# A change to a kernel

A Trainium2 kernel in raw Bass. Each change is traced through the code before it is run; then its result is given, and at the end why.

## The inputs

From the reference program:

~~~python
D_MODEL = 2048
BATCH = 1
SEQ = 256
DEPTH = 1
MIX_WIDTH = D_MODEL
GDN_WIDTH = MIX_WIDTH // 2
GDN_HEAD_DIM = 128
GDN_HEADS = GDN_WIDTH // GDN_HEAD_DIM
GDN_CHUNK = 64
CONV_WIDTH = 4
RG_WIDTH = MIX_WIDTH - GDN_WIDTH
RG_BLOCKS = 8
RG_BLOCK_DIM = RG_WIDTH // RG_BLOCKS
LRU_C = 8.0
N_GROUPS = 4
EXPERTS_PER_GROUP = 8
N_EXPERTS = N_GROUPS * EXPERTS_PER_GROUP
TOP_K = 2
EXPERT_FF = D_MODEL // 4
NORM_EPS = 1e-6
IN_COLS = 4 * GDN_WIDTH + 2 * GDN_HEADS + 2 * RG_WIDTH
kernel_name = "hymba_gdn_rglru_hmoe_block"
~~~

The reference program's inputs, by name, type and shape:

~~~text
x: float32 [1, 256, 2048]
norm_mix_w: float32 [1, 2048]
w_in: float32 [1, 2048, 6160]
gdn_conv_w: float32 [1, 4, 3072]
gdn_a_log: float32 [1, 8]
gdn_dt_bias: float32 [1, 8]
gdn_norm_w: float32 [1, 128]
rg_conv_w: float32 [1, 4, 1024]
rg_conv_b: float32 [1, 1024]
rg_w_rgate: float32 [1, 8, 128, 128]
rg_b_rgate: float32 [1, 1024]
rg_w_igate: float32 [1, 8, 128, 128]
rg_b_igate: float32 [1, 1024]
rg_lambda: float32 [1, 1024]
rg_norm_w: float32 [1, 1024]
w_out: float32 [1, 2048, 2048]
norm_ffn_w: float32 [1, 2048]
router_w_group: float32 [1, 2048, 4]
router_b_group: float32 [1, 4]
router_w_expert: float32 [1, 2048, 32]
router_b_expert: float32 [1, 32]
expert_w1: float32 [1, 32, 2048, 512]
expert_w3: float32 [1, 32, 2048, 512]
expert_w2: float32 [1, 32, 512, 2048]
norm_final_w: float32 [2048]
~~~

## The kernel

This version passes the check below. Parts that the changes do not touch are left out, as marked.

~~~python
from contextlib import ExitStack
import numpy as np
import concourse.bass as bass
from concourse import mybir
F32 = mybir.dt.float32
F32R = mybir.dt.float32r
I32 = mybir.dt.int32
BF16 = mybir.dt.bfloat16
U32 = mybir.dt.uint32
ALU = mybir.AluOpType
ACT = mybir.ActivationFunctionType
AX = mybir.AxisListType
P = 128
D = 2048
T = 256
NT = T // P
KD = D // P
NH = 8
HD = 128
TAPS = 4
GW = NH * HD
NG = 4
EG = 8
NE = NG * EG
FF = 512
FC = FF // P
SLOTS = 64
PIECE = 2048
RING = 3
COMB = (6, 7, 0, 1)
WOUT = [(n, c) for n in range(4) for c in (0, 2)] + [(n, c) for n in range(4) for c in (1, 3)]
LEVELS = 7
EPS = 1e-6
QSCALE = float(HD) ** -0.5
GELU_C = 0.044715
GELU_S = 0.7978845608028654
HD2 = D // 2
NP = NE // 2
QUAD = 4
NQUAD = NE // QUAD
C_ID = 0
C_BIG = C_ID + P
C_LV = C_BIG + P
C_TRI = C_LV + LEVELS * P
C_ONE = C_TRI + P
C_IO = C_ONE + P
C_GRP = C_IO + SLOTS
C_SEL = C_GRP + NE
C_END = C_SEL + 16
Q_CONV = 0
Q_RGC = 12
Q_CB = 16
Q_BR = 17
Q_BI = 18
Q_LAM = 19
Q_RGN = 20
Q_NG = 21
Q_OFF = 23
Q_BETA = 24
NQ = 26
# ... lines 61 to 74 left out
class Link:
    def __init__(self, eng, sem):
        self.eng, self.sem, self.base, self.n = eng, sem, 0, 0
    def __call__(self, ins):
        ins.then_inc(self.sem, 1)
        self.n += 1
        self.eng.wait_ge(self.sem, self.base + self.n)
        return ins
    def enter(self, turn, per):
        if not isinstance(self.base, int) or self.n:
            self.start = self.base + self.n
        else:
            self.start = self.base
        self.base, self.n, self.per = self.start + turn * per, 0, per
    def leave(self, turns):
        assert self.n == self.per, f"{self.sem} per body: {self.n}, not {self.per}"
        self.base, self.n = self.start + turns * self.per, 0
PER_DVE = 21
def build(nc, ins, out, slots=SLOTS):
# ... lines 94 to 96 left out
    with ExitStack() as ctx:
        def sb(name, shape, dt=F32):
            return ctx.enter_context(nc.sbuf_tensor(name, shape, dt))
        def sem(name):
            return ctx.enter_context(nc.semaphore(name))
        bank = [ctx.enter_context(nc.psum_tensor(f"bank{i}", [P, 512], F32)) for i in range(8)]
        with ExitStack() as rounded:
            def sbr(name, shape):
                return rounded.enter_context(nc.sbuf_tensor(name, shape, F32R))
            parts = sbr("act_parts", [P, 2, KD, T])
            wparts = sbr("w_parts", [P, RING, 2, PIECE])
            sbr("ew5_r", [P, 4096])
# ... lines 109 to 121 left out
        class Region:
            def __init__(self, ap, size):
                self.ap, self.size, self.at = ap, size, 0
            def take(self, *dims):
                n = int(np.prod(dims))
                a = self.ap[:, self.at:self.at + n]
                self.at += n
                assert self.at <= self.size, (self.at, self.size)
                if len(dims) == 1:
                    return a
                names = "abcd"[:len(dims)]
                return a.rearrange(f"p ({' '.join(names)}) -> p {' '.join(names)}", **dict(zip(names, dims)))
        raw = fw[:, 0:RING * PIECE].rearrange("p (s n) -> p s n", s=RING)
        R1 = Region(ew[:, 5, :], 4096)
        R1b = Region(hT[:, :, :].rearrange("p a b -> p (a b)"), 4096)
        R2 = Region(ye[:, :, :].rearrange("p a b -> p (a b)"), 2048)
        R3 = Region(misc[:, :], 2688)
        cq = R1.take(3, T)
        th = R1.take(3, T)
        A = R1.take(2, 3, P)
        Dk = R1.take(3, P)
        vt = R1.take(NT, P)
        yv = R1.take(3, P)
        sq = R1.take(2, T)
        atm = R1b.take(LEVELS, NT, P)
        tt = R1b.take(2, NT, P)
        pm = R1b.take(NT, P)
        on = R1b.take(NT, P)
        dg = R1b.take(NT, P)
        sqy = R1b.take(T)
        yb = R1b.take(T)
        xc = R2.take(T)
        gg = R2.take(T)
        sz = R2.take(T)
        zr = R2.take(T)
        lru = R3.take(6, T)
        thz = R3.take(T)
        xr = R3.take(T)
        gl2 = R3.take(T)
        rgw = R3.take(2, P)
        prm = sb("prm", [P, NQ, NH])
        pc = sb("pc", [P, NQ])
        ph = sb("ph", [P, NQ])
        gnw = sb("gnw", [P, 1])
        mixw = sb("mixw", [P, KD])
        ffnw = sb("ffnw", [P, KD])
        sums = sb("sums", [P, NT, 4])
        k1 = sb("k1", [P, NT])
        wk = sb("wk", [P, NT])
        cqc = sb("cqc", [P, NT])
# ... lines 172 to 228 left out
        R5.take(NT, 2, 3 * SLOTS)
        R5r = Region(parts[:, 0].rearrange("p a b -> p (a b)"), 4096)
        R5r.at = R5.at - NT * 2 * 3 * SLOTS
        pickr = R5r.take(NT, 2, 3 * SLOTS)
# ... lines 233 to 257 left out
        s_xss = sem("s_xss")
        s_xh = sem("s_xh")
        s_xT = sem("s_xT")
        s_hT = sem("s_hT")
        s_hTa = sem("s_hTa")
        s_ba = sem("s_ba")
        s_bath = sem("s_bath")
        s_barow = sem("s_barow")
        s_lex = sem("s_lex")
        s_par = sem("s_par")
        s_alog = sem("s_alog")
        s_tokT = sem("s_tokT")
        s_prm = sem("s_prm")
        s_proj = sem("s_proj")
        s_conv = sem("s_conv")
        s_th = sem("s_th")
        s_silu = sem("s_silu")
        s_evac = sem("s_evac")
        s_rx = sem("s_rx")
        s_gsq = sem("s_gsq")
        s_gv = sem("s_gv")
        s_gth = sem("s_gth")
        s_gate = sem("s_gate")
        s_sel = sem("s_sel")
        s_gb = sem("s_gb")
        s_rgmm = sem("s_rgmm")
        s_ri = sem("s_ri")
        s_la = sem("s_la")
        s_a = sem("s_a")
        s_m2 = sem("s_m2")
        s_mu = sem("s_mu")
        s_y = sem("s_y")
        s_kk = sem("s_kk")
        s_sq2 = sem("s_sq2")
        s_ssm = sem("s_ssm")
        s_vT = sem("s_vT")
        s_vt = sem("s_vt")
# ... lines 295 to 375 left out
        BLOCK_COL = [0, GW, 2 * GW, 3 * GW, 4 * GW + 2 * NH, 5 * GW + 2 * NH]
# ... lines 377 to 379 left out
        CAP = slots
        @block.sync
        def _(sp):
# ... lines 383 to 400 left out
            def slot_free(g):
                sp.wait_ge(s_restD, g - RING + 1)
            def load_block(h, b):
                sp.dma_start(raw[:, b % RING].rearrange("p (k n) -> p k n", k=KD),
                             w_in_v[:, :, bass.ds(h * P + BLOCK_COL[b], P)]).then_inc(s_win[b % RING], 16)
            def load_rg(h):
                sp.dma_start(rgw[:, 0, :], rg_w_rgate[0, h]).then_inc(s_rgw, 16)
                sp.dma_start(rgw[:, 1, :], rg_w_igate[0, h]).then_inc(s_rgw, 16)
# ... lines 409 to 431 left out
            def load_expert(e, piece):
                half, which = piece // 2, piece % 2
                if piece < 4:
                    src = (expert_w1, expert_w3)[which][0, e].rearrange("(p c k) n -> p c (k n)", p=P, c=2)[:, half]
                else:
                    src = expert_w2[0, e].rearrange("(p c k) n -> p c (k n)", p=P, c=2)[:, which]
                sp.dma_start(ewp[piece], src).then_inc(s_ew[piece], 16)
            sp.wait_ge(s_mixL, 3)
            sp.wait_ge(s_mixLP, 2)
# ... lines 441 to 464 left out
        def _(pe):
            def mm(o, l, r, start, stop):
                return nc.tensor.matmul(o, l, r, start=start, stop=stop, skip_group_check=True)
            def tr(o, i, n=P):
                return nc.tensor.transpose(o, i, ident[0:n, 0:n])
# ... lines 470 to 475 left out
                    pe.wait_ge(s_xh, NT)
                if k2 >= 4:
                    pe.wait_ge(s_hT if k2 % 2 == 0 else s_hTa, (k2 - 4) // 2 + 1)
                for k in range(2):
                    for t in range(NT):
                        l = tr(bank[k2 % 4][:, (k * NT + t) * P:(k * NT + t + 1) * P],
                               xn[:, t, (2 * k2 + k) * P:(2 * k2 + k + 1) * P])
                l.then_inc(s_xT, 1)
            pe.wait_ge(s_hT, 4)
            pe.wait_ge(s_hTa, 4)
            pe.wait_ge(s_wba, 16)
            for k in range(KD):
                l = mm(bank[4][0:16, 0:T], wba[:, k, :], hT[:, k, :], k == 0, k == KD - 1)
            l.then_inc(s_ba, 1)
            def wait_piece(g):
                pe.wait_ge(s_restD, g + 1)
            def project(h):
                for b in range(6):
                    o = bank[b % 2][:, 0:T]
                    wait_piece(h * 6 + b)
                    if b >= 2 or not isinstance(h, int):
                        pe.wait_ge(s_evac, h * 6 + b - 1)
                    w = wparts[:, b % RING].rearrange("p a (k n) -> p a k n", k=KD)
                    for k in range(KD):
                        mm(o, w[:, 0, k, :], parts[:, 0, k, :], k == 0, False)
                        mm(o, w[:, 0, k, :], parts[:, 1, k, :], False, False)
                        l = mm(o, w[:, 1, k, :], parts[:, 0, k, :], False, k == KD - 1)
                        if k == KD - 1:
                            l.then_inc(s_proj, 1)
                        yield
            def keys(h):
                pe.wait_ge(s_silu, h * 3 + 2)
                mm(bank[5][:, :], cq[:, 1, 0:P], cq[:, 0:2, :].rearrange("p b i -> p (b i)"), True, True)
                mm(bank[4][:, 0:T], cq[:, 1, P:T], cq[:, 0:2, P:T], True, True).then_inc(s_kk, 1)
                pe.wait_ge(s_sq2, h + 1)
                for b in (1, 0):
                    for t in range(NT):
                        c = T + (1 - b) * NT + t
                        l = mm(bank[4][:, c:c + 1], sq[:, b, t * P:(t + 1) * P], ones[:, 0:1], True, True)
                l.then_inc(s_ssm, 1)
            def values(h):
                pe.wait_ge(s_aq, h + 1)
                pe.wait_ge(s_silu, h * 3 + 3)
                for t in range(NT):
                    l = tr(bank[5][:, t * P:(t + 1) * P], cq[:, 2, t * P:(t + 1) * P])
                l.then_inc(s_vT, 1)
            def gates(h):
                pe.wait_ge(s_rgw, h * 32 + 32)
                pe.wait_ge(s_rx, h + 1)
                pe.wait_ge(s_D, h + 1)
                mm(bank[6][:, 0:T], rgw[:, 0, :], xc, True, True)
                mm(bank[6][:, T:], rgw[:, 1, :], xc, True, True).then_inc(s_rgmm, 1)
            def decay_rows(h):
                pe.wait_ge(s_sel, h + 1)
                mm(bank[6][:, 0:3 * P], cst[0:16, C_ONE:C_ONE + P], rsel[:, :, :].rearrange("p a b -> p (a b)"),
                   True, False)
                mm(bank[6][:, 0:P], idb[:, :], bigm[:, :], False, False)
                mm(bank[6][:, 2 * P:3 * P], idb[:, :], bigm[:, :], False, True).then_inc(s_gb, 1)
            def norms(h):
                pe.wait_ge(s_on, h + 1)
                for t in range(NT):
                    l = tr(bank[7][:, T + t * P:T + (t + 1) * P], on[:, t, :])
                l.then_inc(s_oT, 1)
                pe.wait_ge(s_dg, h + 1)
                mm(bank[6][:, 0:T], ones, dg.rearrange("p t i -> p (t i)"), True, True).then_inc(s_rb, 1)
            def heads(h, fill, last_done, nxt):
                fill(6)
                for lv in range(1, LEVELS):
                    pe.wait_ge(s_atm, h * (LEVELS - 1) + lv)
                    pe.wait_ge(s_T, h * (LEVELS - 1) + lv)
                    for t in range(NT):
                        l = mm(bank[3][:, T + t * P:T + (t + 1) * P], atm[:, lv, t, :], tt[:, 0, t, :], True, True)
                    l.then_inc(s_P, 1)
                    fill(4)
                    pe.wait_ge(s_Pc, h * (LEVELS - 1) + lv)
                    if lv < LEVELS - 1:
                        pe.wait_ge(s_X, h * (LEVELS - 1) + lv)
                        for t in range(NT):
                            l = mm(bank[2][:, t * P:(t + 1) * P], tt[:, 1, t, :], pm[:, t, :], True, True)
                    if lv >= LEVELS - 2:
                        for t in range(NT):
                            l = mm(bank[2][:, T + t * P:T + (t + 1) * P], pm[:, t, :], tt[:, 1, t, :], True, True)
                    l.then_inc(s_U, 1)
                    fill(5)
                    if lv == 2:
                        values(h)
                    if lv == 3 and last_done:
                        pe.wait_ge(s_ri, h * 2 + 2)
                        norms(h - 1)
                    if lv == 5:
                        if last_done:
                            pe.wait_ge(s_mix, h * 2)
                        if nxt is not None:
                            decay_rows(nxt)
                pe.wait_ge(s_X, h * (LEVELS - 1) + LEVELS - 1)
                pe.wait_ge(s_vt, h + 1)
                mm(bank[5][:, 0:P], tt[:, 1, 0, :], vt[:, 0, :], True, True).then_inc(s_y0m, 1)
                fill(4)
                pe.wait_ge(s_y0, h + 1)
                mm(bank[5][:, P:2 * P], A[:, 1, 1, :], yv[:, 0, :], True, True).then_inc(s_r1m, 1)
                pe.wait_ge(s_w, h + 1)
                mm(bank[7][:, 0:P], A[:, 0, 0, :], yv[:, 0, :], True, True)
                mm(bank[7][:, P:T], A[:, 0, 1, :], yv[:, 0, :], False, False)
                fill(4)
                pe.wait_ge(s_r1, h + 1)
                mm(bank[5][:, 2 * P:3 * P], tt[:, 1, 1, :], yv[:, 1, :], True, True).then_inc(s_y1m, 1)
                fill(4)
                pe.wait_ge(s_y1, h + 1)
                mm(bank[7][:, P:T], A[:, 0, 2, :], yv[:, 2, :], False, True).then_inc(s_o, 1)
                fill(8)
            def square_sums(h):
                pe.wait_ge(s_sqy, h + 1)
                for t in range(NT):
                    l = mm(bank[4][:, T + 4 + t:T + 5 + t], sqy[:, t * P:(t + 1) * P], ones[:, 0:1], True, True)
                l.then_inc(s_ssy, 1)
# ... lines 591 to 602 left out
            decay_rows(0)
            gates(0)
            def body(i, first):
                steps = project(i)
                def fill(n):
                    for _ in range(n):
                        next(steps, None)
                heads(i - 1, fill, not first, i)
                square_sums(i - 1)
                keys(i)
                for _ in steps:
                    pass
                gates(i)
# ... lines 616 to 631 left out
            def early():
                pe.wait_ge(s_evac, NH * 6)
                for m in range(8):
                    if m < 2:
                        pe.wait_ge(s_mixL, m + 1)
                    elif m % 2 == 0:
                        pe.wait_ge(s_x2e, m // 2)
                    yield from wo(m, bank[0:2], m % 2 == 0, m % 2 == 1)
            steps = early()
            share = iter((0, 3, 3, 5, 5, 2, 3, 2, 3, 3, 3, 2, 3, 3, 3, 3, 2))
            def fill_w(n):
                for _ in range(next(share)):
                    next(steps)
# ... lines 645 to 651 left out
            def transposes(n):
                pe.wait_ge(s_x2, n + 1)
                for k in range(4):
                    for t in range(NT):
                        l = tr(bank[2 * n + k // 2][:, (k % 2 * NT + t) * P:(k % 2 * NT + t + 1) * P],
                               x2[:, t, (4 * n + k) * P:(4 * n + k + 1) * P])
                l.then_inc(s_h2mm, 1)
            def logits(n):
                if n == 0:
                    pe.wait_ge(s_rws, 1)
                pe.wait_ge(s_h2T, n + 1)
                for k in range(4 * n, 4 * n + 4):
                    for t in range(NT):
                        l = mm(bank[t][:, 0:NG + NE], hT[:, k, t * P:(t + 1) * P], rw[:, k, :],
                               k == 0, k == KD - 1)
                return l
# ... lines 668 to 689 left out
            mm(bank[5][:, 2 * NE:3 * NE], one, hot[:, 0:NE], True, False)
            mm(bank[5][:, 2 * NE:3 * NE], one, hot[:, NE:], False, True).then_inc(s_rank, 1)
            pe.wait_ge(s_hnH, NT)
            pe.wait_ge(s_nr, 1)
            rounds = pe.value_load(nrounds[0:1, 0:1], min_val=1, max_val=T // CAP)
            def gather_mm(o, k, t, lo, first, last):
                return mm(o, (hn_lo if lo else hn_hi)[t][:, k * P:(k + 1) * P], pickr[:, t, :, 0:P], first, last)
            def gate_slots():
                for j in range(QUAD):
                    for t in range(NT):
                        c = j // 2 * 3 * SLOTS + j % 2 * SLOTS
                        l = mm(bank[7][64:64 + SLOTS, j:j + 1],
                               pick[:, t].rearrange("p a s -> p (a s)")[:, c:c + SLOTS],
                               gq[:, t, j:j + 1], t == 0, t == NT - 1)
                l.then_inc(s_gsm, 1)
# ... lines 705 to 733 left out
            def combine(n, pair):
# ... lines 735 to 738 left out
                for i in range(8):
# ... lines 740 to 744 left out
                    c = slice(col % 2 * 512, col % 2 * 512 + 512)
                    mm(o, w, y_hi[:, col // 2, c], True, False)
                    mm(o, w, y_lo[col // 2][:, c], False, True).then_inc(s_comb, 1)
            def places(n, first):
                if not first:
                    for t in range(NT):
                        pe.wait_ge(s_add[t], n * 8)
                for pair in range(2):
                    for v in range(2):
                        for t in range(NT):
                            l = tr(bank[6 + pair][:, (v * NT + t) * P:(v * NT + t + 1) * P],
                                   pick[:, t, pair, v * SLOTS:v * SLOTS + P])
                l.then_inc(s_placeT_mm, 1)
            def quad(n, q, first, last):
                for j in range(QUAD):
                    e = pe.snap(n * QUAD + j)
                    for half in range(2):
                        if j == 0:
                            pe.wait_ge(s_xeA, n * 4 + 2 + 2 * half)
                            pe.wait_ge(s_xeD, n * 4 + 2 + 2 * half)
                        for which in range(2):
                            pe.wait_ge(s_ew[half * 2 + which], e * 16 + 16)
                        for k in range(KD // 2):
                            for which in range(2):
                                l = mm(bank[2][which * 64:which * 64 + 64, :],
                                       xT[:, half * 8 + k, j * SLOTS:(j + 1) * SLOTS],
                                       ewp[half * 2 + which].rearrange("p (k n) -> p k n", n=FF)[:, k, :],
                                       half == 0 and k == 0, half == 1 and k == KD // 2 - 1)
                                if k == KD // 2 - 1:
                                    l.then_inc(s_ed, 1)
# ... lines 775 to 777 left out
                    l.then_inc(s_HT, 1)
                    if j == 0 and not first:
                        combine(pe.snap(n - 1), 1)
                    if j == 1:
                        places(n, first)
                    if j == 2:
                        combine(n, 0)
                    if j == 3 and not last:
                        gather_next(pe.snap(n + 1))
                    pe.wait_ge(s_g, e + 1)
                    if j == 0:
                        if not first:
                            pe.wait_ge(s_yeD, e)
                    else:
# ... lines 792 to 803 left out
            with pe.Fori(0, rounds) as r:
                gather_first(pe.snap(r * NQUAD))
                quad(pe.snap(r * NQUAD), 0, True, False)
                with pe.Fori(1, NQUAD - 1) as q:
                    quad(pe.snap(r * NQUAD + q), q, False, False)
                quad(pe.snap(r * NQUAD + (NQUAD - 1)), NQUAD - 1, False, True)
                combine(pe.snap(r * NQUAD + (NQUAD - 1)), 1)
        @block.scalar
        def _(act):
# ... lines 813 to 815 left out
            for t in range(NT):
                link(act.activation(junk, xn[:, t], ACT.Square, accum_out=stat[:, t:t + 1]))
            act.activation(stat[:, 2:4], stat[:, 0:2], ACT.Sqrt, scale=1.0 / D, bias=eps_c[:, 0:1]).then_inc(s_xss, 1)
            act.wait_ge(s_par, 1)
            for k2 in range(1, KD // 2, 2):
                act.wait_ge(s_xT, k2 + 1)
                for k in range(2):
                    l = act.activation(hT[:, 2 * k2 + k, :], bank[k2 % 4][:, k * T:(k + 1) * T], ACT.Copy,
                                       scale=mixw[:, 2 * k2 + k:2 * k2 + k + 1])
                l.then_inc(s_hTa, 1)
            for c in range(4):
                act.wait_ge(s_hT, c + 1)
                act.wait_ge(s_hTa, c + 1)
                act.activation(parts[:, 0, c * 4:c * 4 + 4, :], hT[:, c * 4:c * 4 + 4, :], ACT.Copy).then_inc(s_hH, 1)
            def high(g, slot, use, halves=(0, 1)):
                act.wait_ge(s_win[slot], use * 16)
                if not (isinstance(g, int) and g < RING):
                    act.wait_ge(s_proj, g - RING + 1)
                for i in halves:
                    cols = slice(i * PIECE // 2, (i + 1) * PIECE // 2)
                    act.activation(wparts[:, slot, 0, cols], raw[:, slot, cols], ACT.Copy).then_inc(s_high, 1)
            for g in range(RING):
                high(g, g, 1)
            act.wait_ge(s_alog, 32)
            act.activation(par16[0:16, 2:3], par16[0:16, 0:1], ACT.Exp).then_inc(s_lex, 1)
            act.wait_ge(s_par, 2)
            act.activation(lamt[:, 1], lamt[:, 0], ACT.Exp, scale=-1.0).then_inc(s_lex, 1)
            act.wait_ge(s_ba, 1)
            act.activation(bar[0:16, 0], bank[4][0:16, 0:T], ACT.Tanh, scale=0.5).then_inc(s_bath, 1)
            act.wait_ge(s_barow, 1)
            act.activation(bar[0:16, 3], bar[0:16, 2], ACT.Exp, scale=-1.0).then_inc(s_bath, 1)
            def evac(h, b):
                act.wait_ge(s_proj, h * 6 + b + 1)
                src = bank[b % 2][:, 0:T]
                if b == 3:
                    act.activation(thz, src, ACT.Tanh, scale=0.5)
                act.activation((th[:, 0], th[:, 1], th[:, 2], zr, xr, gg)[b], src, ACT.Copy).then_inc(s_evac, 1)
            def tanh_half(h, b):
                act.wait_ge(s_conv, h * 3 + b + 1)
                act.activation(th[:, b], cq[:, b], ACT.Tanh, scale=0.5).then_inc(s_th, 1)
            def squares(h):
                act.wait_ge(s_silu, h * 3 + 2)
                act.activation(sq.rearrange("p b i -> p (b i)"), cq[:, 0:2, :].rearrange("p b i -> p (b i)"),
                               ACT.Square).then_inc(s_sq2, 1)
            def decays(h):
                act.wait_ge(s_gb, h + 1)
                for q, bias in ((0, Q_NG), (1, Q_OFF), (2, Q_NG + 1)):
                    l = act.activation(Dk[:, q], bank[6][:, q * P:(q + 1) * P], ACT.Exp, bias=pc[:, bias:bias + 1])
                l.then_inc(s_D, 1)
            def out_squares(h):
                act.wait_ge(s_o, h + 1)
                for t in range(NT):
                    l = act.activation(junk1, bank[7][:, t * P:(t + 1) * P], ACT.Square, accum_out=oss[:, t:t + 1])
                    link(l)
            def roots(h):
                act.wait_ge(s_w, h + 1)
                for t in range(NT):
                    act.activation(fr[:, t:t + 1], oss[:, t:t + 1], ACT.Sqrt, scale=1.0 / HD, bias=cqc[:, t:t + 1])
                act.wait_ge(s_k1, h + 2)
                act.activation(fr[:, 2:4], ysum[:, :], ACT.Sqrt).then_inc(s_rt, 1)
            def scaled(h):
                act.wait_ge(s_f, h + 1)
                for t in range(NT):
                    l = act.activation(on[:, t, :], bank[7][:, t * P:(t + 1) * P], ACT.Copy, scale=fi[:, t:t + 1])
                l.then_inc(s_on, 1)
                for t in range(NT):
                    l = act.activation(dg[:, t, :], ident, ACT.Copy, scale=fi[:, 2 + t:3 + t])
                l.then_inc(s_dg, 1)
            def values(h):
                act.wait_ge(s_vT, h + 1)
                act.wait_ge(s_sdk, h + 1)
                for t in range(NT):
                    l = act.activation(vt[:, t, :], bank[5][:, t * P:(t + 1) * P], ACT.Copy, scale=sdk[:, t:t + 1])
                l.then_inc(s_vt, 1)
            def gates(h):
                act.wait_ge(s_rgmm, h + 1)
                act.wait_ge(s_ph, h + 1)
                act.activation(lru[:, 0], bank[6][:, 0:T], ACT.Tanh, scale=0.5, bias=ph_bias(0)).then_inc(s_ri, 1)
                act.activation(lru[:, 1], bank[6][:, T:], ACT.Tanh, scale=0.5, bias=ph_bias(1)).then_inc(s_ri, 1)
            def gelu_square(h):
                act.wait_ge(s_evac, h * 6 + 6)
                act.activation(gl2, gg, ACT.Square, scale=GELU_C ** 0.5).then_inc(s_gsq, 1)
            def factors(h):
                act.wait_ge(s_la, h + 1)
                act.activation(lru[:, 3], lru[:, 2], ACT.Exp)
                act.activation(lru[:, 4], lru[:, 2], ACT.Exp, scale=2.0)
                act.activation(lru[:, 5], lru[:, 2], ACT.Tanh).then_inc(s_a, 1)
                act.wait_ge(s_gv, h + 1)
                act.activation(gl2, gl2, ACT.Tanh, scale=GELU_S).then_inc(s_gth, 1)
            def key_norms(h):
                act.wait_ge(s_k1, h + 1)
                act.activation(sdk[:, :], k1[:, :], ACT.Sqrt).then_inc(s_sdk, 1)
                act.wait_ge(s_m2, h + 1)
                act.activation(lru[:, 4], lru[:, 5], ACT.Sqrt, scale=-1.0).then_inc(s_mu, 1)
            def y_square(h):
                act.wait_ge(s_y, h + 1)
                act.activation(sqy, yb, ACT.Square, scale=0.5).then_inc(s_sqy, 1)
            def heads(h, between):
                between(0)
                for lv in range(1, LEVELS):
                    act.wait_ge(s_P, h * (LEVELS - 1) + lv)
                    act.activation(pm, bank[3][:, T:].rearrange("p (t i) -> p t i", t=NT), ACT.Copy).then_inc(s_Pc, 1)
                    between(lv)
                act.wait_ge(s_y0m, h + 1)
                act.activation(yv[:, 0, :], bank[5][:, 0:P], ACT.Copy).then_inc(s_y0, 1)
                between(LEVELS)
                act.wait_ge(s_y1m, h + 1)
                act.activation(yv[:, 2, :], bank[5][:, 2 * P:3 * P], ACT.Copy).then_inc(s_y1, 1)
                between(LEVELS + 1)
            def ph_bias(i):
                return ph[:, Q_BR + i:Q_BR + i + 1]
            for b in range(6):
                evac(0, b)
                if b < 5:
                    high(b + RING, b % RING, b // RING + 2)
                if 1 <= b <= 3:
                    tanh_half(0, b - 1)
            squares(0)
            act.wait_ge(s_sel, 1)
            decays(0)
            gelu_square(0)
            gates(0)
            PER = 2
            def body(i, first):
                h = i - 1
                def between(n):
                    if n == 0:
                        high(h * 6 + 8, 2, h * 2 + 3, (0,))
                    elif n == 1:
                        factors(h)
                        high(h * 6 + 8, 2, h * 2 + 3, (1,))
                    elif n == 2:
                        evac(i, 0)
                        if not first:
                            roots(h - 1)
                        key_norms(h)
                    elif n == 3:
                        values(h)
                        if not first:
                            scaled(h - 1)
                        high(i * 6 + 3, 0, i * 2 + 2)
                    elif n == 4:
                        evac(i, 1)
                        tanh_half(i, 0)
                    elif n == 5:
                        high(i * 6 + 4, 1, i * 2 + 2)
                    elif n == 6:
                        evac(i, 2)
                        decays(i)
                        tanh_half(i, 1)
                    elif n == 7:
                        y_square(h)
                        high(i * 6 + 5, 2, i * 2 + 2)
                    elif n == 8:
                        squares(i)
                        evac(i, 3)
                        high(i * 6 + 6, 0, i * 2 + 3)
                        tanh_half(i, 2)
                heads(h, between)
                evac(i, 4)
                high(i * 6 + 7, 1, i * 2 + 3)
                out_squares(h)
                evac(i, 5)
                gelu_square(i)
                gates(i)
            body(1, True)
            with act.Fori(2, NH) as i:
                link.enter(i - 2, PER)
                body(i, False)
                link.leave(NH - 2)
            def high_out(m):
                high(NH * 6 + m, m % RING, NH * 2 + m // RING + 1)
            def mix_high():
                act.wait_ge(s_proj, NH * 6)
                act.wait_ge(s_mix, 8)
                for lo, hi in ((0, 4), (8, 12)):
                    act.activation(parts[:, 0, lo:hi, :], mixT[:, lo:hi, :], ACT.Copy).then_inc(s_mixH, 1)
            def mix_high_late():
                act.wait_ge(s_mix, 2 * NH - 2)
                for lo, hi in ((4, 7), (12, 15)):
                    act.activation(parts[:, 0, lo:hi, :], mixT[:, lo:hi, :], ACT.Copy).then_inc(s_mixH, 1)
            def between(n):
                h = NH - 1
# ... lines 999 to 1023 left out
            act.wait_ge(s_mix, 2 * NH)
            act.activation(parts[:, 0].rearrange("p (a b) t -> p a b t", b=NH)[:, :, NH - 1, :],
                           mixT[:, :, :].rearrange("p (a b) t -> p a b t", b=NH)[:, :, NH - 1, :], ACT.Copy)\
                .then_inc(s_mixH, 1)
            for m in range(10, 12):
                high_out(m)
            for n in range(4):
# ... lines 1031 to 1038 left out
                for i in range(2):
                    l = act.activation(hT[:, 4 * n + 2 * i:4 * n + 2 * i + 2, :],
                                       bank[2 * n + i][:, :].rearrange("p (k i) -> p k i", k=2), ACT.Copy)
                l.then_inc(s_h2T, 1)
            act.wait_ge(s_sumd, 1)
            act.activation(stat[:, 2:4], stat[:, 0:2], ACT.Sqrt, scale=1.0 / D, bias=eps_c[:, 0:1]).then_inc(s_hss, 1)
            act.wait_ge(s_rstd, 1)
            act.wait_ge(s_proj, NH * 6 + 16)
            for t in range(NT):
                act.activation(hn_hi[t].rearrange("q (k p) -> q k p", k=KD), x2[:, t].rearrange("q (p k) -> q k p", k=KD),
                               ACT.Copy, scale=stat[:, 4 + t:5 + t]).then_inc(s_hnH, 1)
            act.wait_ge(s_gex, 1)
            for t in range(NT):
# ... lines 1052 to 1059 left out
            def gate_slots(n):
                act.wait_ge(s_gsm, n + 1)
                act.activation(gs[64:64 + SLOTS, :], bank[7][64:64 + SLOTS, 0:QUAD], ACT.Copy).then_inc(s_gs, 1)
            def gathered(n, banks):
                for g in (1, 3, 5, 7):
                    act.wait_ge(s_xg, n * 8 + g + 1)
                    for c in range(2):
                        l = act.activation(xT[:, 2 * g + c, :], bank[banks[g]][:, c * T:(c + 1) * T], ACT.Copy,
                                           scale=ffnp[:, 2 * g + c:2 * g + c + 1])
                    l.then_inc(s_xeA, 1)
            def quad(n, last):
                for j in range(QUAD):
                    e = act.snap(n * QUAD + j)
                    act.wait_ge(s_ed, e * 6 + 4)
                    if j == 0:
                        act.wait_ge(s_gs, n + 1)
                    act.activation(hs, bank[2][:, :], ACT.Copy, scale=gs[:, j:j + 1]).then_inc(s_hs, 1)
                    act.wait_ge(s_HT, e + 1)
                    act.activation(eth, bank[3][:, :].rearrange("p (k i) -> p k i", k=FC)[:, :, 0:SLOTS],
                                   ACT.Tanh, scale=0.5).then_inc(s_eth, 1)
                    if j == 1:
                        act.wait_ge(s_placeT_mm, n + 1)
                        for pair in range(2):
                            l = act.activation(placeT[:, pair].rearrange("p v t -> p (v t)"), bank[6 + pair][:, :],
                                               ACT.Copy)
                        l.then_inc(s_placeT, 1)
                    if j == 3 and not last:
                        nn = act.snap(n + 1)
                        gate_slots(nn)
                        gathered(nn, (0, 1) * 4)
                    act.wait_ge(s_ed, e * 6 + 6)
                    for side in range(2):
                        for i in range(2):
                            act.activation(y_hi[side * 64:side * 64 + 64, side ^ (j % 2), i * 512:(i + 1) * 512],
                                           bank[4 + i][side * 64:side * 64 + 64, :], ACT.Copy).then_inc(s_yeA, 1)
            with act.Fori(0, rounds) as r:
                gate_slots(act.snap(r * NQUAD))
                gathered(act.snap(r * NQUAD), range(8))
                with act.Fori(0, NQUAD - 1) as q:
                    quad(act.snap(r * NQUAD + q), False)
                quad(act.snap(r * NQUAD + (NQUAD - 1)), True)
            for t in range(NT):
                act.wait_ge(s_add[t], rounds * (4 * NP))
                link(act.activation(junk2, x2[:, t], ACT.Square, accum_out=stat[:, t:t + 1]))
                act.activation(stat[:, 2 + t:3 + t], stat[:, t:t + 1], ACT.Sqrt, scale=1.0 / D,
                               bias=eps_c[:, 0:1]).then_inc(s_frt, 1)
        @block.vector
        def _(dve):
            link = Link(dve, l_dve)
            V = nc.vector
            def log1p(out_, u, tmp, x2_, r_):
                link(V.tensor_scalar(tmp, u, 2.0, None, ALU.add))
                link(V.reciprocal(r_, tmp))
                link(V.tensor_tensor(tmp, u, r_, ALU.mult))
                link(V.tensor_tensor(x2_, tmp, tmp, ALU.mult))
                link(V.tensor_scalar(r_, x2_, 2.0 / 15, None, ALU.mult))
                for c in (13, 11, 9, 7, 5, 3):
                    link(V.scalar_tensor_tensor(r_, r_, 2.0 / c, x2_, ALU.add, ALU.mult))
                link(V.scalar_tensor_tensor(out_, r_, 2.0, tmp, ALU.add, ALU.mult))
# ... lines 1119 to 1144 left out
            for c in range(4):
                dve.wait_ge(s_hH, c + 1)
                V.tensor_tensor(parts[:, 1, c * 4:c * 4 + 4, :], hT[:, c * 4:c * 4 + 4, :],
                                parts[:, 0, c * 4:c * 4 + 4, :], ALU.subtract).then_inc(s_hL, 1)
            def rest(g, slot):
                dve.wait_ge(s_high, g * 2 + 2)
                V.tensor_tensor(wparts[:, slot, 1, :], raw[:, slot, :], wparts[:, slot, 0, :],
                                ALU.subtract).then_inc(s_restD, 1)
            for g in range(RING):
                rest(g, g)
            B = [bar[0:16, i] for i in range(12)]
# ... lines 1156 to 1171 left out
            V.tensor_tensor(B[7].rearrange("p (c i) -> p c i", c=NT), b8[:, :, P - 1:P].broadcast_to([16, NT, P]),
                            b8, ALU.subtract).then_inc(s_barow, 1)
            def conv_taps(h, o, src, q, step):
                for j in range(TAPS - 1, -1, -1):
                    s = TAPS - 1 - j
                    if s == 0:
                        if q == "rx":
                            i = V.tensor_scalar(o, src, pc[:, Q_RGC + j:Q_RGC + j + 1], pc[:, Q_CB:Q_CB + 1],
                                                ALU.mult, ALU.add)
                        else:
                            i = V.tensor_scalar(o, src, pc[:, j * 3 + q:j * 3 + q + 1], None, ALU.mult)
                        link(i)
                    else:
                        w = pc[:, Q_RGC + j:Q_RGC + j + 1] if q == "rx" else pc[:, j * 3 + q:j * 3 + q + 1]
                        i = V.scalar_tensor_tensor(o[:, s:], src[:, 0:T - s], w, o[:, s:], ALU.mult, ALU.add)
                        if s < TAPS - 1:
                            link(i)
                i.then_inc(step, 1)
            def params(h):
                if isinstance(h, int) and h == 0:
                    link(V.tensor_copy(pc[:, 0:Q_BR], prm[:, 0:Q_BR, 0]))
                else:
                    link(V.tensor_copy(pc[:, :], prm[:, :, h]))
            def conv(h, b):
                dve.wait_ge(s_evac, h * 6 + b + 1)
                conv_taps(h, cq[:, b], th[:, b], b, s_conv)
            def silu(h, b):
                dve.wait_ge(s_th, h * 3 + b + 1)
                V.scalar_tensor_tensor(cq[:, b], th[:, b], 1.0, cq[:, b], ALU.add, ALU.mult).then_inc(s_silu, 1)
            def conv_rx(h):
                dve.wait_ge(s_evac, h * 6 + 5)
                conv_taps(h, xc, xr, "rx", s_rx)
            def silu_z(h):
                V.scalar_tensor_tensor(sz, thz, 1.0, zr, ALU.add, ALU.mult)
            def select(h):
                if not (isinstance(h, int) and h == 0):
                    dve.wait_ge(s_gb, h)
                V.tensor_scalar(rsel[:, :, :], rows[:, :, :], cst[0:16, bass.ds(h + (C_SEL + NH), 1)], None, ALU.mult).then_inc(s_sel, 1)
            def head_params(h):
                V.tensor_copy(ph[:, :], prm[:, :, h]).then_inc(s_ph, 1)
                dve.wait_ge(s_ph, h + 1)
            def gates(h):
                dve.wait_ge(s_gsq, h + 1)
                V.scalar_tensor_tensor(gl2, gl2, 1.0, gg, ALU.add, ALU.mult).then_inc(s_gv, 1)
                dve.wait_ge(s_ri, h * 2 + 2)
                V.tensor_scalar(lru[:, 2], lru[:, 0], 1.0, ph[:, Q_LAM:Q_LAM + 1], ALU.add, ALU.mult).then_inc(s_la, 1)
            def factors(h):
                dve.wait_ge(s_gth, h + 1)
                link(V.scalar_tensor_tensor(gg, gl2, 1.0, gg, ALU.add, ALU.mult))
                dve.wait_ge(s_a, h + 1)
                V.scalar_tensor_tensor(lru[:, 5], lru[:, 4], 1.0, lru[:, 5], ALU.add, ALU.mult).then_inc(s_m2, 1)
            def weights(h):
                dve.wait_ge(s_k1, h + 1)
                link(V.reciprocal(rk[:, :], k1[:, :]))
                link(V.tensor_tensor(wk[:, :], rk[:, :], ph[:, Q_BETA:Q_BETA + NT], ALU.mult))
            def norm_sums(h, last):
                dve.wait_ge(s_ssm, h + 1)
                if last:
                    V.tensor_scalar(ysum[:, :], bank[4][:, T + 4:T + 6], 1.0 / HD, EPS, ALU.mult, ALU.add)
                V.tensor_scalar(k1[:, :], bank[4][:, T:T + NT], 4 * EPS, None, ALU.add).then_inc(s_k1, 1)
            def invert(h):
                dve.wait_ge(s_rt, h + 1)
                V.reciprocal(fi[:, :], fr[:, :]).then_inc(s_f, 1)
            def finish(h, rgn):
                dve.wait_ge(s_oT, h + 1)
                V.scalar_tensor_tensor(mixT[:, h, :], bank[7][:, T:], gnw[:, 0:1], sz, ALU.mult, ALU.mult)\
                    .then_inc(s_mix, 1)
                dve.wait_ge(s_rb, h + 1)
                V.scalar_tensor_tensor(mixT[:, h + NH, :], yb, rgn, bank[6][:, 0:T], ALU.mult, ALU.mult)\
                    .then_inc(s_mix, 1)
                dve.wait_ge(s_mix, h * 2 + 2)
# ... lines 1243 to 1261 left out
            def query_norms(h):
                V.tensor_scalar(cqc[:, :], bank[4][:, T + NT:T + 2 * NT], 4.0 * HD * EPS, 16.0 * HD * EPS * EPS,
                                ALU.mult, ALU.add).then_inc(s_w, 1)
                dve.wait_ge(s_w, h + 1)
            def heads(h, between):
                LU = LEVELS - 1
                between(0)
                for lv in range(1, LEVELS):
                    dve.wait_ge(s_U, h * LU + lv)
                    u = bank[2][:, :].rearrange("p (b t i) -> p b t i", b=2, t=NT)
                    if lv < LU - 1:
                        V.tensor_tensor(tt[:, 0], tt[:, 0], u[:, 0], ALU.subtract).then_inc(s_T, 1)
                        dve.wait_ge(s_T, h * LU + lv + 1)
                        V.transpose(tt[:, 1].rearrange("p t i -> p (t i)"), tt[:, 0].rearrange("p t i -> p (t i)"))\
                            .then_inc(s_X, 1)
                    elif lv == LU - 1:
                        V.tensor_tensor(tt, tt, u, ALU.subtract).then_inc(s_T, 1)
                    else:
                        dve.wait_ge(s_T, h * LU + LU)
                        V.tensor_tensor(tt[:, 1], tt[:, 1], u[:, 1], ALU.subtract).then_inc(s_X, 1)
                    between(lv)
                dve.wait_ge(s_vt, h + 1)
                dve.wait_ge(s_r1m, h + 1)
                V.tensor_tensor(yv[:, 1, :], vt[:, 1, :], bank[5][:, P:2 * P], ALU.subtract).then_inc(s_r1, 1)
                between(LEVELS)
            def recur(h):
                link(V.scalar_tensor_tensor(lru[:, 1], lru[:, 1], 1.0, xc, ALU.add, ALU.mult))
                dve.wait_ge(s_mu, h + 1)
                link(V.scalar_tensor_tensor(lru[:, 2], lru[:, 1], 0.5, lru[:, 4], ALU.mult, ALU.mult))
                link(V.tensor_tensor_scan(lru[:, 0], lru[:, 3], lru[:, 2], 0.0, ALU.mult, ALU.add))
                V.tensor_tensor(yb, lru[:, 0], gg, ALU.mult).then_inc(s_y, 1)
            params(0)
            for b in range(3):
                conv(0, b)
                if b:
                    rest(b + 3, b)
                silu(0, b)
            dve.wait_ge(s_lex, 2)
            log1p(lamt[:, 3], lamt[:, 1], lamt[:, 4], lamt[:, 5], lamt[:, 0])
            link(V.tensor_tensor(lamt[:, 4], lamt[:, 2], lamt[:, 3], ALU.add))
            V.tensor_scalar(prm[:, Q_LAM, :], lamt[:, 4], -0.5 * 8.0, None, ALU.mult)
            rest(6, 0)
            conv_rx(0)
            rest(7, 1)
            silu_z(0)
            dve.wait_ge(s_tokT, 1)
            link(V.tensor_copy(tkn, bank[7][:, 0:P].rearrange("p (q t i) -> p q t i", q=4, t=NT)))
            V.tensor_scalar(prm[:, Q_NG:Q_NG + NT, :], tkn[:, 0, :, NH:], -1.0, None, ALU.mult)
            V.tensor_copy(prm[:, Q_OFF, :], tkn[:, 2, 0, NH:])
            V.tensor_copy(prm[:, Q_BETA:Q_BETA + NT, :], tkn[:, 1, :, 0:NH]).then_inc(s_prm, 1)
            dve.wait_ge(s_prm, 1)
            link(V.tensor_copy(pc[:, Q_NG:], prm[:, Q_NG:, 0]))
            select(0)
            norm_sums(0, False)
            head_params(0)
            system(0)
            def body(i, first):
                h = i - 1
                def between(n):
                    if n == 0:
                        gates(h)
                    elif n == 1:
                        factors(h)
                        rest(h * 6 + 8, 2)
                    elif n == 2:
                        params(i)
                        if not first:
                            invert(h - 1)
                        query_norms(h)
                        conv(i, 0)
                    elif n == 3:
                        rest(i * 6 + 3, 0)
                    elif n == 4:
                        if not first:
                            finish(h - 1, rgp[:, 0:1])
                            silu_z(h)
                        select(i)
                        silu(i, 0)
                    elif n == 5:
                        rest(i * 6 + 4, 1)
                        conv(i, 1)
                    elif n == 6:
                        recur(h)
                        silu(i, 1)
                    elif n == 7:
                        rest(i * 6 + 5, 2)
                        conv(i, 2)
                heads(h, between)
                rest(i * 6 + 6, 0)
                silu(i, 2)
                conv_rx(i)
                link(V.tensor_copy(rgp[:, :], ph[:, Q_RGN:Q_RGN + 1]))
                norm_sums(i, True)
                head_params(i)
                system(i)
                rest(i * 6 + 7, 1)
            body(1, True)
            with dve.Fori(2, NH) as i:
                link.enter(i - 2, PER_DVE)
                body(i, False)
                link.leave(NH - 2)
            def rest_out(m):
                rest(NH * 6 + m, m % RING)
            def mix_rest(n, view):
                dve.wait_ge(s_mixH, n)
                V.tensor_tensor(view(parts[:, 1]), view(mixT[:, :, :]), view(parts[:, 0]), ALU.subtract)\
                    .then_inc(s_mixL, 1)
            def add_out(n, o, step):
                for t in range(NT):
                    l = V.tensor_tensor(x2[:, t, n * 512:(n + 1) * 512], x2[:, t, n * 512:(n + 1) * 512],
                                        o[t][:, :], ALU.add)
                l.then_inc(step, 1)
            def add_early(n):
                dve.wait_ge(s_proj, NH * 6 + 2 * n + 2)
                add_out(n, bank[0:2], s_x2e)
            def between(n):
                h = NH - 1
                if n == 0:
                    gates(h)
                    mix_rest(1, lambda a: a[:, 0:4, :])
                    mix_rest(2, lambda a: a[:, 8:12, :])
# ... lines 1383 to 1504 left out
            def gathered(n, banks):
                for g in (0, 2, 4, 6):
                    dve.wait_ge(s_xg, n * 8 + g + 1)
                    for c in range(2):
                        l = V.tensor_scalar(xT[:, 2 * g + c, :], bank[banks[g]][:, c * T:(c + 1) * T],
                                            ffnp[:, 2 * g + c:2 * g + c + 1], None, ALU.mult)
                    l.then_inc(s_xeD, 1)
            def adds(n, pair):
                m = dve.snap(n * 2 + pair)
                for i in range(8):
                    t, col = i // 4, i % 4
                    x2c = x2[:, t, col * 512:(col + 1) * 512]
                    dve.wait_ge(s_comb, m * 8 + i + 1)
                    V.tensor_tensor(x2c, x2c, bank[COMB[i % 4]][:, :], ALU.add).then_inc(s_add[t], 1)
# ... lines 1519 to 1562 left out
        def _(pool):
            G = nc.gpsimd
            def heads(h):
                pool.wait_ge(s_aa, h + 1)
                for lv in range(1, LEVELS):
                    m = cst[:, C_LV + lv * P:C_LV + (lv + 1) * P].rearrange("p (a i) -> p a i", a=1)
                    G.tensor_tensor(atm[:, lv], A[:, 1, 0:3:2, :], m.broadcast_to([P, NT, P]), ALU.mult).then_inc(s_atm, 1)
# ... lines 1570 to 1579 left out
_INS = ["x", "norm_mix_w", "w_in", "gdn_conv_w", "gdn_a_log", "gdn_dt_bias", "gdn_norm_w", "rg_conv_w", "rg_conv_b",
# ... lines 1581 to 1583 left out
def kernel(**inputs):
# ... lines 1585 to 1590 left out
    for name in _INS:
        a = _np.ascontiguousarray(inputs[name])
        arrays[f"in_{name}_dram"] = a
        args.append(nc.dram_tensor(f"in_{name}_dram", a.shape, _mybir.dt.from_np(a.dtype), kind="ExternalInput").ap())
    arrays["shape_constants"] = constants()
    args.append(nc.dram_tensor("shape_constants", (P, C_END), F32, kind="ExternalInput").ap())
    res = nc.dram_tensor("out_0_dram", (1, T, D), F32, kind="ExternalOutput").ap()
# ... lines 1598 to 1601 left out
~~~

## The check

Each version is built for the chip and then run in the instruction-level simulator with its race detector on. The run must end, and the outputs must be finite and agree with the reference within bounds. A version can fail by a data race, a semaphore race, a deadlock, NaN or inf, wrong values, a read of memory that it has not written, or a refusal by the build. The simulator fills memory that was never written with NaN and refuses most reads of bytes that still belong to an earlier tile.

## Change 1, to the kernel above

~~~diff
--- before.py
+++ after.py
@@ -150,6 +150,7 @@
         dg = R1b.take(NT, P)
         sqy = R1b.take(T)
         yb = R1b.take(T)
+        half = [R1.take(T), R1b.take(T)]
         xc = R2.take(T)
         gg = R2.take(T)
         sz = R2.take(T)
@@ -273,6 +274,8 @@
         s_th = sem("s_th")
         s_silu = sem("s_silu")
         s_evac = sem("s_evac")
+        s_half = sem("s_half")
+        s_thz = sem("s_thz")
         s_rx = sem("s_rx")
         s_gsq = sem("s_gsq")
         s_gv = sem("s_gv")
@@ -491,15 +494,14 @@
                 pe.wait_ge(s_restD, g + 1)
             def project(h):
                 for b in range(6):
-                    o = bank[b % 2][:, 0:T]
+                    o = bank[b % 2]
                     wait_piece(h * 6 + b)
                     if b >= 2 or not isinstance(h, int):
                         pe.wait_ge(s_evac, h * 6 + b - 1)
                     w = wparts[:, b % RING].rearrange("p a (k n) -> p a k n", k=KD)
                     for k in range(KD):
-                        mm(o, w[:, 0, k, :], parts[:, 0, k, :], k == 0, False)
-                        mm(o, w[:, 0, k, :], parts[:, 1, k, :], False, False)
-                        l = mm(o, w[:, 1, k, :], parts[:, 0, k, :], False, k == KD - 1)
+                        mm(o[:, :], w[:, 0, k, :], parts[:, :, k, :], k == 0, False)
+                        l = mm(o[:, 0:T], w[:, 1, k, :], parts[:, 0, k, :], False, k == KD - 1)
                         if k == KD - 1:
                             l.then_inc(s_proj, 1)
                         yield
@@ -846,10 +848,12 @@
             act.activation(bar[0:16, 3], bar[0:16, 2], ACT.Exp, scale=-1.0).then_inc(s_bath, 1)
             def evac(h, b):
                 act.wait_ge(s_proj, h * 6 + b + 1)
-                src = bank[b % 2][:, 0:T]
-                if b == 3:
-                    act.activation(thz, src, ACT.Tanh, scale=0.5)
-                act.activation((th[:, 0], th[:, 1], th[:, 2], zr, xr, gg)[b], src, ACT.Copy).then_inc(s_evac, 1)
+                if b >= 2 or not isinstance(h, int):
+                    act.wait_ge(s_evac, h * 6 + b - 1)
+                act.activation(half[b % 2], bank[b % 2][:, T:], ACT.Copy).then_inc(s_half, 1)
+            def tanh_z(h):
+                act.wait_ge(s_evac, h * 6 + 4)
+                act.activation(thz, zr, ACT.Tanh, scale=0.5).then_inc(s_thz, 1)
             def tanh_half(h, b):
                 act.wait_ge(s_conv, h * 3 + b + 1)
                 act.activation(th[:, b], cq[:, b], ACT.Tanh, scale=0.5).then_inc(s_th, 1)
@@ -931,10 +935,11 @@
                 if 1 <= b <= 3:
                     tanh_half(0, b - 1)
             squares(0)
+            tanh_z(0)
             act.wait_ge(s_sel, 1)
             decays(0)
+            gates(0)
             gelu_square(0)
-            gates(0)
             PER = 2
             def body(i, first):
                 h = i - 1
@@ -975,9 +980,10 @@
                 evac(i, 4)
                 high(i * 6 + 7, 1, i * 2 + 3)
                 out_squares(h)
+                tanh_z(i)
                 evac(i, 5)
+                gates(i)
                 gelu_square(i)
-                gates(i)
             body(1, True)
             with act.Fori(2, NH) as i:
                 link.enter(i - 2, PER)
@@ -1192,16 +1198,23 @@
                     link(V.tensor_copy(pc[:, 0:Q_BR], prm[:, 0:Q_BR, 0]))
                 else:
                     link(V.tensor_copy(pc[:, :], prm[:, :, h]))
+            def join(h, b):
+                dve.wait_ge(s_half, h * 6 + b + 1)
+                V.tensor_tensor((th[:, 0], th[:, 1], th[:, 2], zr, xr, gg)[b], bank[b % 2][:, 0:T], half[b % 2],
+                                ALU.add).then_inc(s_evac, 1)
             def conv(h, b):
+                join(h, b)
                 dve.wait_ge(s_evac, h * 6 + b + 1)
                 conv_taps(h, cq[:, b], th[:, b], b, s_conv)
             def silu(h, b):
                 dve.wait_ge(s_th, h * 3 + b + 1)
                 V.scalar_tensor_tensor(cq[:, b], th[:, b], 1.0, cq[:, b], ALU.add, ALU.mult).then_inc(s_silu, 1)
             def conv_rx(h):
+                join(h, 4)
                 dve.wait_ge(s_evac, h * 6 + 5)
                 conv_taps(h, xc, xr, "rx", s_rx)
             def silu_z(h):
+                dve.wait_ge(s_thz, h + 1)
                 V.scalar_tensor_tensor(sz, thz, 1.0, zr, ALU.add, ALU.mult)
             def select(h):
                 if not (isinstance(h, int) and h == 0):
@@ -1211,6 +1224,7 @@
                 V.tensor_copy(ph[:, :], prm[:, :, h]).then_inc(s_ph, 1)
                 dve.wait_ge(s_ph, h + 1)
             def gates(h):
+                join(h, 5)
                 dve.wait_ge(s_gsq, h + 1)
                 V.scalar_tensor_tensor(gl2, gl2, 1.0, gg, ALU.add, ALU.mult).then_inc(s_gv, 1)
                 dve.wait_ge(s_ri, h * 2 + 2)
@@ -1301,6 +1315,7 @@
             link(V.tensor_tensor(lamt[:, 4], lamt[:, 2], lamt[:, 3], ALU.add))
             V.tensor_scalar(prm[:, Q_LAM, :], lamt[:, 4], -0.5 * 8.0, None, ALU.mult)
             rest(6, 0)
+            join(0, 3)
             conv_rx(0)
             rest(7, 1)
             silu_z(0)
@@ -1336,16 +1351,17 @@
                             finish(h - 1, rgp[:, 0:1])
                             silu_z(h)
                         select(i)
+                        conv(i, 1)
                         silu(i, 0)
                     elif n == 5:
                         rest(i * 6 + 4, 1)
-                        conv(i, 1)
                     elif n == 6:
+                        conv(i, 2)
                         recur(h)
                         silu(i, 1)
                     elif n == 7:
                         rest(i * 6 + 5, 2)
-                        conv(i, 2)
+                        join(i, 3)
                 heads(h, between)
                 rest(i * 6 + 6, 0)
                 silu(i, 2)
~~~

### Trace

1. Hunks in order.
 - `half` takes 256 columns from R1 (`ew[:, 5]`) and 256 from R1b (`hT`).
 - Semaphores `s_half` and `s_thz` are new.
 - PE `project` writes all 512 columns of bank 0 or 1, with moving operand `parts[:, :, k, :]`, then adds the `w` low part on `0:T`.
 - ACT `evac` copies only `bank[b % 2][:, T:]` to `half`; `tanh_z` replaces the Tanh for b=3; `gates` and `gelu_square` swap.
 - DVE `join` adds the halves, writes the old destinations and now raises `s_evac`; it is called from `conv`, `conv_rx`, `gates` and directly for b=3.
 - `silu_z` waits `s_thz`. `conv(i, 1)` moves from slot 5 to 4 and `conv(i, 2)` from 7 to 6; `join(i, 3)` enters slot 7.

2. Space. R1 held 768+768+768+384+256+384+512 = 3840, and now 4096 of 4096; the assert is `<=`. R1b held 1792+512+256+256+256+256+256 = 3584, and now 3840. R2 and R3 do not change.

3. Is the matmul legal and right? `parts` is [P, 2, KD, T], so the operand is [P, 2, 256], 512 columns into one 2 KiB bank, which is the Trainium skill's limit for one matmul output. Mixed ranks already occur: `mm(bank[4][:, 0:T], cq[:, 1, P:T], cq[:, 0:2, P:T]...)`. Columns 0:256 collect hi·hi + lo·hi, columns 256:512 collect hi·lo, and `join` adds them: the same three terms. At k=0 the start covers the whole bank, so its bits are set before the narrower matmul accumulates. The upper half never gets a stop. The skill's PSUM page says `last_mm` has no observable effect, and `skip_group_check=True` is passed; ACT `decays` likewise reads columns whose only matmul, in `decay_rows`, has stop False.

4. `join` operands: one PSUM input and one SBUF input, SBUF output, all from partition 0. Only one tensor input comes from PSUM, as VectorE requires.

5. Does `half[1]` destroy `hT` too early? It lies in columns 3584:3840, chunk k=14. Its readers are the `wba` matmuls, the `s_hH` copies and the `s_hL` subtractions. `evac(0, 1)` waits `s_proj` 2, whose matmuls waited for `s_restD`; on DVE `rest` follows the subtractions, and these waited `s_hH` of the copies on ACT. Closed. Late loads into `ew[:, 5]` are partly in unprinted lines; the last read of `half[0]` is `join(7, 4)`, before the final head.

6. Bank handoff. For piece g, PE waits `s_evac >= g-1`, meaning `join(g-2)` is done, and that join waited `s_half`, so the ACT read of that bank is done too. ACT and DVE do not read one bank together: `dve.wait_ge(s_half, h * 6 + b + 1)`.

7. The exception is h=1 as a Python int, where b=0 and 1 skip the wait. Can PE overwrite bank 0 before `join(0, 4)`? `gates(0)` on PE waits `s_rx` 1, from `conv_rx(0)`, after that join. Bank 1 and `join(0, 5)`: that join now sits in DVE `between(0)`. PE fills are 6, 4, 5, so piece 7 (17th step) begins in the first fill of lv=2, behind `pe.wait_ge(s_T, 2)`. DVE raises `s_T` to 2 in lv=1, after `between(0)`. `evac(1, 0)` and `evac(1, 1)` inherit both orders through `s_proj` 7 and 8, so `half` is safe as well.

8. Prologue, for a cycle. DVE `join(0,0)` needs half 1; `silu(0,0)` needs `tanh_half(0,0)`, behind `evac(0,1)`, which needs `s_proj` 2 only. `silu(0,1)` sits behind `evac(0,2)`, which needs evac 1. `silu(0,2)` sits behind `evac(0,3)`, which needs evac 2. Then `join(0,3)` and `join(0,4)` give 4 and 5. `silu_z(0)` needs `tanh_z(0)`, behind `evac(0,5)`: piece 5 needs evac 4, already given. ACT then runs `decays`, `gates`, and `gelu_square` waiting evac 6 from `join(0,5)`, after `system(0)`. Had `gelu_square` stayed first it would hold `gates` back; after the swap, the printed lines before `system(0)` need nothing behind it. The body of `system` is left out.

9. Loop body, with i between 2 and 7.
 - Slot 2: `evac(i,0)` needs `s_proj` 6i+1, reached in the lv=2 fills (19 of 16 steps); `join` follows. Piece 2 starts at step 33, lv=3, after `s_U`, and DVE has slot 2 in hand by then.
 - Slot 4: ACT `evac(i,1)` precedes `tanh_half(i,0)`; DVE `conv(i,1)` precedes `silu(i,0)`. The order matches, so no crossing.
 - Piece 3 starts at step 49, in lv=5 after `s_U`, needing `join(i,1)` from slot 4.
 - Slot 6: `evac(i,2)` needs piece 2, finished at step 48. `join(i,2)` unlocks step 65, which PE meets after `s_w`, before `s_y1m`. DVE does slot 6 before waiting `s_r1m`, which PE has already issued.
 - Slot 7: `join(i,3)` needs `evac(i,3)`, in ACT slot 8 behind `s_y1m`. PE needs `s_r1`, which DVE raises before slot 7. It also needs `s_silu` 3i+2, from slot 6.
 - Step 81 falls in the drain after `keys(i)`, needing evac 6i+4; `evac(i,5)` comes after `tanh_z(i)`, which needs the same 6i+4.
 No cycle appears.

10. Overwrites by the moved work. `cq[:, 1]` of the old head was last read by `keys` and `squares`; `cq[:, 2]` by PE `values` at lv=2; both precede. `zr`: `join(i,3)` in slot 7 follows `silu_z(h)` in slot 4, which waited `s_thz`. `thz`: `tanh_z(i)` waits for that join's `s_evac`. `gg`: `join(i,5)` follows `recur(h)`; `gl2` is rewritten only after that join, so after `factors(h)`. The read of `gg` in DVE `gates` goes through `s_gsq`, itself behind `s_evac`, so the same-engine read-after-write has a semaphore.

11. Counts. `join` uses no `link`, and the moved convolutions keep theirs, so PER_DVE stays 21 and ACT PER stays 2. Each head raises `s_half` and `s_evac` six times. The tail's `gates(7)` runs `join(7,5)` in slot 0, giving 48 for `early()`; the first tail fill takes 0 steps, so PE cannot block there before lv=1. `s_thz` ends at 8 for `silu_z(7)`, whose tail call is left out, as is the rest of tail `between`.

12. Weighing. No printed line leaves an access unordered or a wait unmet. The riskiest new access is PE's write of bank 1 for piece 7 against `join(0, 5)`, closed by `pe.wait_ge(s_T, h * (LEVELS - 1) + lv)` at lv=2. The version is expected to pass, with residual doubt in unseen uses of the two region tails.

Verdict before the run: it passes the check (chance of passing: 83 in 100).

### Result

The version passed the check. It also gave the right result on a Trainium2 chip.

## Why change 1 passed

A near version deadlocked:

~~~text
DeadlockException: Deadlock detected!
simulate(): machine quiescent with 28 timeline(s) still parked — deadlock:
  core 0 I-3320: parked on SemWait { wait: SyncWait { sync_type: semaphore, id: 144, ant_name: Some("s_sel"), wait_mode: sem_ge_imm, wait_value: Some(1), wait_reg: None }, receive_overhead_ns: 4 }
  core 0 I-4211: parked on SemWait { wait: SyncWait { sync_type: semaphore, id: 138, ant_name: Some("s_thz"), wait_mode: sem_ge_imm, wait_value: Some(1), wait_reg: None }, receive_overhead_ns: 7 }
[cut]
~~~

From that version to this one:

~~~diff
--- before.py
+++ after.py
@@ -936,6 +936,6 @@
                     tanh_half(0, b - 1)
             squares(0)
+            tanh_z(0)
             act.wait_ge(s_sel, 1)
-            tanh_z(0)
             decays(0)
             gates(0)
~~~

The change makes DVE's `silu_z` wait for ACT: `dve.wait_ge(s_thz, h + 1)`. In the prologue DVE runs `silu_z(0)` before `select(0)`, and `select(0)` raises `s_sel` to 1. ACT in turn has `act.wait_ge(s_sel, 1)` before `decays(0)`. So `tanh_z(0)` must come before that wait on ACT, and here it does.

The near version puts `tanh_z(0)` after it. ACT then waits for `s_sel` 1, which needs DVE to pass `silu_z(0)`; DVE waits for `s_thz` 1, which needs ACT to reach `tanh_z(0)`. The message shows this pair: I-4211 waits on `s_thz` at 1, a wait that among the printed lines only DVE's `silu_z(0)` makes, and I-3320 on `s_sel` at 1, which is ACT or PE, whose `decay_rows(0)` has the same wait. The other parked timelines are cut.

In the passing order, `tanh_z(0)` itself waits only for `s_evac` 4. DVE gives that in `join(0, 3)`, before `silu_z(0)`. `squares(0)` ahead of it needs `s_silu` 2, also given earlier. The kernel before the change computed `thz` inside `evac`, ahead of the `s_sel` wait.

The deciding rule comes from the code: each engine runs its printed waits in order, so two waits may not each precede the other's increment. The message confirms it.

The trace in hindsight. Step 8 decided it: `silu_z(0)` needs `tanh_z(0)`, which follows `evac(0, 5)` and needs only values already given. It never names `act.wait_ge(s_sel, 1)`, the first of the waits that `tanh_z(0)` must precede, so the nearest risk was closed without being stated. Recounted: regions 4096 and 3840; steps 17, 33, 49, 65 and 81 fall where stated. Steps 5, 8 and 11 leaned on left-out lines (`system`, late region use, the tail). The result settles those doubts for this simulator run, and the chip run gave the right result.

To carry over. When a value's producer moves to its own call and its consumer gains a semaphore wait, list what each engine must still issue around both: the producer must precede any wait whose increment follows the consumer.
